# A change to a kernel

A Trainium2 kernel in raw Bass. Each change is traced through the code before it is run; then its result is given, and at the end why.

## The inputs

From the reference program:

~~~python
D_MODEL = 2048
BATCH = 1
SEQ = 256
DEPTH = 1
HG_HEADS = 8
HG_KDIM = 128
HG_VDIM = 128
HG_QF = HG_HEADS * HG_KDIM
HG_WIDTH = HG_HEADS * HG_VDIM
HG_CHUNK = 64
AT_HEADS = 16
AT_KV_HEADS = 2
AT_HEAD_DIM = 64
AT_GROUP = AT_HEADS // AT_KV_HEADS
AT_WIDTH = AT_HEADS * AT_HEAD_DIM
AT_KV_WIDTH = AT_KV_HEADS * AT_HEAD_DIM
WINDOW = 128
BLOCK = 128
D_FF = 4 * D_MODEL
EPS = 1e-6
SPLIT_SIZES = (HG_QF, HG_QF, HG_WIDTH, HG_WIDTH, AT_WIDTH, AT_KV_WIDTH, AT_KV_WIDTH, D_MODEL, D_MODEL)
D_IN = sum(SPLIT_SIZES)
N_DIFF_HEADS = 8
DIFF_QK_DIM = 64
DIFF_V_DIM = 2 * DIFF_QK_DIM
N_DSA_HEADS = 8
DSA_HEAD_DIM = 128
N_IDX_HEADS = 16
IDX_DIM = 64
INDEX_TOPK = 256
D_FF_2 = ((8 * D_MODEL // 3 + 255) // 256) * 256
ROPE_THETA = 500000.0
ROPE_FRACTION = 4
Q_BLOCK = 128
ADA_CHUNKS = 6
RMS_EPS = 1e-6
DIFF_Q = N_DIFF_HEADS * 2 * DIFF_QK_DIM
DIFF_K = N_DIFF_HEADS * 2 * DIFF_QK_DIM
DIFF_V = N_DIFF_HEADS * DIFF_V_DIM
DSA_Q = N_DSA_HEADS * DSA_HEAD_DIM
IDX_K = IDX_DIM
def setup_inputs(seed=0):
    out = dict(first_inputs(seed))
    for name, value in second_inputs(seed + 1).items():
        if name != "x":
            out[name + "_2"] = value
    return out
def setup_inputs(seed=0):
    import zlib
    import numpy as np
    out = dict(_drawn_inputs(seed))
    spreads = {}
    factors = {'q_norm': 3.48,
     'k_norm': 3.366,
     'sinks': 6.792,
     'g_attn_pre_2': 3.259,
     'g_attn_post_2': 4.676,
     'g_ffn_pre_2': 3.479,
     'g_ffn_post_2': 4.841,
     'lambda_q1_2': 64.0,
     'lambda_k1_2': 200.0,
     'lambda_q2_2': 4.103,
     'g_diff_sub_2': 5.543}
    for name, (base, spread) in spreads.items():
        noise = np.random.default_rng([zlib.crc32(name.encode()), seed]).standard_normal(out[name].shape)
        drawn = base * np.exp(spread * noise) if base else spread * noise
        out[name] = __import__('jax').numpy.asarray(drawn.astype(out[name].dtype))
    for name, factor in factors.items():
        out[name] = (out[name] * factor).astype(out[name].dtype)
    return out
~~~

## The kernel

This version passes the check below. Parts that the changes do not touch are left out, as marked.

~~~python
from contextlib import ExitStack
import numpy as np
import concourse.bass as bass
from concourse import mybir
F32 = mybir.dt.float32
F32R = mybir.dt.float32r
I32 = mybir.dt.int32
ACT = mybir.ActivationFunctionType
ALU = mybir.AluOpType
AX = mybir.AxisListType
P = 128
T = 256
D = 2048
# ... lines 14 to 19 left out
QT = (slice(0, P), slice(P, SC))
# ... lines 21 to 23 left out
C_NMIX, C_NFFN, C_GAPRE, C_GAPOST, C_GFPRE, C_GFPOST, C_C, C_LB, C_HG, C_GD, C_QN, C_KN = (
# ... lines 25 to 29 left out
    def __init__(self, before, steps, wide=None):
# ... lines 31 to 74 left out
def build(nc, x, norm_mix, w_in, lb_logits, hg_norm, q_norm, k_norm, sinks, w_hg_out, w_at_out,
# ... lines 76 to 84 left out
    with ctx:
# ... lines 86 to 107 left out
        x_back = at("x_back", [P, 2, D], F32, 96)
        mix_rows = at("mix_rows", [P, 2, D], F32, 124)
        f_rows = at("f_rows", [P, 2, D], F32, 124)
        ff_rows = at("ff_rows", [P, 2, D], F32, 156)
# ... lines 112 to 121 left out
        spread_in = [(at("spread_in0", [52, 1024], F32, 168), slice(0, 1024)),
                     (at("spread_in1", [52, 256], F32, 122.5), slice(1024, 1280))]
# ... lines 124 to 165 left out
        row_root = [sm_cols[:, 178 + 2 * i:180 + 2 * i] for i in range(5)]
# ... lines 167 to 198 left out
        def sem(name):
            if name not in sems:
                sems[name] = ctx.enter_context(nc.semaphore(name))
            return sems[name]
# ... lines 203 to 210 left out
        block = ctx.enter_context(nc.Block())
# ... lines 212 to 216 left out
        @block.sync
        def _(sp):
# ... lines 219 to 321 left out
            for q in range(4):
                sp.wait_ge(sem("row_updated"), 8 + q + 1)
                sp.dma_start(out[0, 0:P, 512 * q:512 * q + 512], x_back[:, 0, 512 * q:512 * q + 512]
# ... lines 325 to 328 left out
        R_OUT, R_A, R_MIXED, R_F, R_FF = range(5)
# ... lines 330 to 342 left out
        def half(m):
            return slice(64 * (m % 2), 64 * (m % 2) + 64)
        def vsems(name):
            return {s: sem(f"{name}_{s}") for s in (
# ... lines 347 to 362 left out
        @block.tensor
        def _(pe):
# ... lines 365 to 388 left out
            def across(a, p, panels, b, lhs, split=None, after={}, apart=0):
# ... lines 390 to 394 left out
                def tokens(h, i):
                    slot = (2 * p + h) % WH_SLOTS
                    sums = ps[:, b + i, :]
                    for kk in range(2):
                        k = 2 * h + kk
                        hi, lo = lhs(k, i * P), lhs(k, T + i * P)
                        w = slice(512 * kk, 512 * kk + 512)
# ... lines 402 to 459 left out
            def pair_sums(ns, b, part=None):
                for n in part or ns:
                    _, kind, row, _ = pair_norms[n]
# ... lines 463 to 884 left out
        @block.scalar
        def _(act):
            def feed(h, dp):
# ... lines 888 to 893 left out
                nc.scalar.activation(wh[:, h % WH_SLOTS, :], raw[:, slot, HALF * q:HALF * (q + 1)], ACT.Copy
# ... lines 895 to 918 left out
            def copy_halves(t, dt, p_end, dp, widths=(P, P, P, P)):
                last = len(widths) - 1
                for n, m in enumerate(widths):
# ... lines 922 to 926 left out
                    nc.scalar.activation(te[0:m, n, :], ps[0:m, bank(t, n), T:2 * T], ACT.Copy
# ... lines 928 to 937 left out
            def row_roots(i, count, tokens=slice(0, 2)):
                act.wait_ge(sem("row_reduced"), count)
                nc.scalar.activation(row_root[i][:, tokens], row_sum[i][:, tokens], ACT.Sqrt, bias=eps, scale=1.0 / D
                                     ).then_inc(sem("row_rooted"), 1)
            FIRST, OTHERS = slice(0, 1), slice(1, 2)
            def ffn_high(q):
                for k in range(4 * q, 4 * q + 4):
                    act.wait_ge(sem("rows_turned"), k // 2 + 1)
                    nc.scalar.activation(hs[:, k, 0:T], ps[:, (4, 5, 6, 7, 0, 1, 2, 3)[k // 2], k % 2 * T:k % 2 * T + T],
                                         ACT.Copy, scale=cols[:, C_NFFN + k:C_NFFN + k + 1]
# ... lines 948 to 959 left out
            def hs_high(f, j):
                for k in (2 * j, 2 * j + 1):
                    act.wait_ge(sem("hs_value"), ND * f + k + 1)
                    nc.scalar.activation(hs[:, k, 0:T], ts[:, k % 4, :], ACT.Copy).then_inc(sem("hs_hi"), 1)
            def rows_out(a, p_end, b, dst, d):
                for r in range(2):
# ... lines 966 to 969 left out
                    nc.scalar.activation(dst[:, r, 512 * d:512 * d + 512], ps[:, b + r, :], ACT.Copy
# ... lines 971 to 978 left out
            def pair_roots(ns, b):
# ... lines 980 to 982 left out
                nc.scalar.activation(rstd[0:20, 1, :], ps[0:20, b, 0:T], ACT.Sqrt, bias=eps[0:20, :],
                                     scale=1.0 / 64).then_inc(sem("set_rooted"), 1)
# ... lines 985 to 989 left out
            for t in range(2):
# ... lines 991 to 993 left out
                if t == 0:
                    act.wait_ge(sem("vectors_turned"), 1)
                    nc.scalar.activation(cols[:, 0:ND], ps[:, 3, 0:ND], ACT.Copy).then_inc(sem("cols_ready"), 1)
            act.wait_ge(sem("x_squared"), 2)
            nc.scalar.activation(x_root, x_sum, ACT.Sqrt, bias=eps, scale=1.0 / D).then_inc(sem("x_rooted"), 1)
            def first_high(j):
                act.wait_ge(sem("xn_turned"), j + 1)
                for a in range(2):
                    k = 2 * j + a
                    nc.scalar.activation(hs[:, k, 0:T], ps[:, 4 + j % 4, a * T:(a + 1) * T], ACT.Copy,
                                         scale=cols[:, C_NMIX + k:C_NMIX + k + 1]).then_inc(sem("hs_hi"), 1)
# ... lines 1005 to 1013 left out
            def trig_table(w):
# ... lines 1015 to 1018 left out
                nc.scalar.activation(trig[:, w, 0, :], trig[:, w, 0, :], ACT.Sin, bias=half_pi, scale=-1.0
                                     ).then_inc(sem("trig_made"), 1)
            for s in range(2):
                for h in range(8):
# ... lines 1023 to 1025 left out
                    if (s, h) == (0, 6):
                        act.wait_ge(sem("vectors_turned"), 2)
                        nc.scalar.activation(cols[:, ND:NCOL], ps[:, 4, P + ND:P + NCOL], ACT.Copy
                                             ).then_inc(sem("cols_ready"), 1)
                        nc.scalar.activation(bada, ps[:, 4, 0:96], ACT.Copy).then_inc(sem("cols_ready"), 1)
# ... lines 1031 to 1043 left out
            def hg_values(d):
                for i in range(2):
# ... lines 1046 to 1049 left out
                    nc.scalar.activation(z[:, Z_HI + 4 * d:Z_HI + 4 * d + 4, i * P:(i + 1) * P],
                                         ps[:, 4 * d + i, :].rearrange("p (h c) -> p h c", h=4), ACT.Copy
# ... lines 1052 to 1056 left out
            def hg_exps(lo, n, shifted):
                b = slice(lo % 4, lo % 4 + n)
                act.wait_ge(sem("hg_shifted"), shifted)
                nc.scalar.activation(eb[:, b, :], ea[:, b, :], ACT.Exp, scale=-1.0).then_inc(sem("hg_exp"), 1)
                nc.scalar.activation(ec[:, b, :], cum[:, lo:lo + n, :], ACT.Exp).then_inc(sem("hg_exp"), 1)
                nc.scalar.activation(ea[:, b, :], ea[:, b, :], ACT.Exp).then_inc(sem("hg_exp"), 1)
                nc.scalar.activation(ed[:, b, :], ed[:, b, :], ACT.Exp, scale=-1.0).then_inc(sem("hg_exp"), 1)
# ... lines 1064 to 1066 left out
            for s in range(6, 11):
                for h in range(8):
# ... lines 1069 to 1089 left out
                    if (s, h) == (9, 4):
                        act.wait_ge(sem("spread_in"), 32)
                        for part, cols_ in spread_in:
                            nc.scalar.activation(spread[:, cols_], part[:], ACT.Copy
# ... lines 1094 to 1099 left out
            def keys_out(t0, n, count, b):
                act.wait_ge(sem("keys_doubled"), count)
                nc.scalar.activation(z[:, t0:t0 + n, :], ps[:, b, 0:n * T].rearrange("p (a t) -> p a t", a=n),
                                     ACT.Copy).then_inc(sem("keys_ready"), 1)
            def hg_token(h):
# ... lines 1105 to 1107 left out
                nc.scalar.activation(tok[:, h % 2, :, :], ps[:, 4, 0:T].rearrange("p (a c) -> p a c", a=2),
                                     ACT.Copy).then_inc(sem("hg_tok"), 1)
# ... lines 1110 to 1120 left out
            def swa_pt(u):
                if u >= 2:
                    act.wait_ge(SWA["mixed"], 2 * (u - 1))
                for j in range(2):
                    act.wait_ge(SWA["turned"], 2 * u + j + 1)
                    nc.scalar.activation(pt1[:, 2 * (u % 2) + j, :], ps[:, 6 + j, 0:3 * P], ACT.Copy
                                         ).then_inc(SWA["pt_ready"], 1)
            def swa_high(u):
                act.wait_ge(sem("ohg_lo"), 8)
                act.wait_ge(SWA["mixed"], 2 * (u + 1))
                nc.scalar.activation(oat[:, u, 0:T], ps[:, 6, 0:T], ACT.Copy).then_inc(SWA["out_hi"], 1)
            def heads_of_first(n):
# ... lines 1133 to 1145 left out
                if n == 24:
                    act.wait_ge(sem("v_turned"), 1)
                    nc.scalar.activation(vt1[:], ps[:, 7, 0:2 * P].rearrange("p (a c) -> p a c", a=2), ACT.Copy
                                         ).then_inc(sem("v_ready"), 1)
                if n == 28:
                    for h in range(8):
                        act.wait_ge(sem("hg_gated"), h // 2 + 1)
                        nc.scalar.activation(ohg[:, h, 0:T], z[:, Z_HI + h, :], ACT.Copy).then_inc(sem("ohg_hi"), 1)
# ... lines 1154 to 1159 left out
            def gates_out(s):
                if s:
                    act.wait_ge(sem("gate_stored"), 16 * s)
                for i in range(2):
# ... lines 1164 to 1167 left out
                    nc.scalar.activation(gs[:, i, :], ps[:, (2, 0)[s % 2] + i, :], ACT.Copy
# ... lines 1169 to 1186 left out
            def mixed_high(q):
                for k in range(4 * q, 4 * q + 4):
                    act.wait_ge(sem("mixed_turned"), k // 2 + 1)
                    nc.scalar.activation(hs[:, k, 0:T], ps[:, (4, 0)[q % 2] + k % 4 // 2, k % 2 * T:k % 2 * T + T], ACT.Copy
# ... lines 1191 to 1208 left out
            def hidden(c):
                for s in range(4):
                    p, t = LF1.panel + 4 * s, LF1.step + 4 * c + s
                    for h in range(8):
                        feed(2 * p + h + 4, 32 * c)
                        if (c, s) == (0, 0):
# ... lines 1215 to 1219 left out
                            if h == 5:
                                act.wait_ge(sem("norm_summed"), 1)
                                nc.scalar.activation(rstd[:, 0, :], ps[:, bank(LF1.step + 1, 0), 0:T], ACT.Copy
                                                     ).then_inc(sem("rooted"), 1)
                    copy_halves(t, 0, p + 4, 32 * c)
                    for n in range(4):
                        act.wait_ge(sem("ff_value"), 16 * c + 4 * s + n + 1)
                        nc.scalar.activation(ff[:, 4 * s + n, 0:T], ts[:, n, :], ACT.Copy
# ... lines 1228 to 1233 left out
            def down(c):
                for d in range(4):
                    p = LF1.panel + 16 + 4 * d
                    for h in range(8):
# ... lines 1238 to 1240 left out
                        if (c, d, h) == (3, 3, 7):
                            row_square(8 * R_A + 7, R_A, x_rows, 3, 1, across_summed, 40)
                            row_roots(R_A, 3, OTHERS)
# ... lines 1244 to 1285 left out
            def dsa_pt(u):
                if u >= 2:
                    act.wait_ge(DSA["mixed"], 2 * (u - 1))
                for j in range(2):
                    act.wait_ge(DSA["turned"], 2 * u + j + 1)
                    nc.scalar.activation(pt1[:, 2 * (u % 2) + j, :], ps[:, 6 + j, 0:3 * P], ACT.Copy
                                         ).then_inc(DSA["pt_ready"], 1)
            def dsa_high(u):
                act.wait_ge(DSA["mixed"], 2 * (u + 1))
                nc.scalar.activation(z[:, Z_SQ + 2 * u:Z_SQ + 2 * u + 2, :],
                                     ps[:, 6, :].rearrange("p (a t) -> p a t", a=2), ACT.Copy
                                     ).then_inc(DSA["out_hi"], 1)
            def diff_pt(u):
# ... lines 1299 to 1302 left out
                nc.scalar.activation(pt1[:, u % 2, :], ps[:, 6, 0:3 * P], ACT.Copy).then_inc(DIFF["pt_ready"], 1)
            def diff_high(u):
                act.wait_ge(DIFF["mixed"], u + 1)
                nc.scalar.activation(z[:, Z_DV + u, :], ps[:, 7, 0:T], ACT.Copy).then_inc(DIFF["out_hi"], 1)
            def attention_high(tiles):
                for j in tiles:
                    src = z[:, (Z_SQ if j < 8 else Z_DV - 8) + j, :]
                    nc.scalar.activation(hs[:, j, 0:T], src, ACT.Copy).then_inc(sem("hs_hi"), 1)
            def heads_of_second(n):
                if n == 25:
                    keys_out(Z_IK, 1, 2, 7)
                    act.wait_ge(sem("v_turned"), 2)
                    nc.scalar.activation(vts[:], ps[:, 6, 0:2 * P].rearrange("p (a c) -> p a c", a=2), ACT.Copy
                                         ).then_inc(sem("v_ready"), 1)
                    nc.scalar.activation(iw, ps[:, 6, 2 * P:2 * P + 32].rearrange("p (a c) -> p a c", a=2), ACT.Copy,
                                         scale=1.0 / 32).then_inc(sem("v_ready"), 1)
# ... lines 1319 to 1347 left out
                if n == 90:
                    act.wait_ge(sem("spread_in"), 48)
                    nc.scalar.activation(spread[:], spread_in2[:], ACT.Copy).then_inc(sem("spread_loaded"), 1)
# ... lines 1351 to 1360 left out
                if n == 98:
                    act.wait_ge(DIFF["turned"], 8)
                    act.dma_start(x_back[:], spill_v).then_inc(sem("xt_reloaded"), 16)
# ... lines 1364 to 1374 left out
            def narrow_out(i):
                for n in range(4):
# ... lines 1377 to 1380 left out
                    nc.scalar.activation(z[:, narrow_tile(i, n), :], ps[:, n, 0:T], ACT.Copy
# ... lines 1382 to 1389 left out
            def values_out(d):
                act.wait_ge(sem("rope_done"), 18)
                for i in range(2):
# ... lines 1393 to 1396 left out
                    nc.scalar.activation(vtd[:, i, 4 * d:4 * d + 4, :],
                                         ps[:, 2 * d + i, :].rearrange("p (h c) -> p h c", h=4), ACT.Copy
                                         ).then_inc(sem("v_ready"), 1)
            for d in range(2):
                p = L7V.panel + 4 * d
                for h in range(8):
                    if h == 7:
                        values_out(d)
                    feed(2 * p + h + 4, 0)
                    heads_of_second(2 * (p - L7.panel) + h)
            for s in range(4):
                p = L8A.panel + 2 * s
                for h in range(4):
                    feed(2 * p + h + 4, 0)
                    heads_of_second(2 * (p - L7.panel) + h)
                if s == 0:
                    act.wait_ge(DIFF["scored"], 16)
                rows_out(40 + s, p + 2, 2 * (s % 2), mix_rows, s)
            for s in range(4):
                p = L8B.panel + 2 * s
                for h in range(4 if s < 3 else 0):
                    feed(2 * p + h + 4, 0)
                    if s and h == 1:
                        row_squares(R_MIXED, mix_rows, s - 1, across_summed, 38 + 2 * s)
            last = 8 * R_MIXED
            row_squares(R_MIXED, mix_rows, 2, across_summed, 44)
            row_square(last + 6, R_MIXED, mix_rows, 3, 0, across_summed, 47)
            row_roots(R_MIXED, 4, FIRST)
            feed(2 * LF2.panel, 0)
            for d in range(4):
                row_square(last + 7 + d, R_F, x_back, d, 0, sem("row_updated"), d + 1)
            row_square(last + 11, R_MIXED, mix_rows, 3, 1, across_summed, 48)
            row_roots(R_MIXED, 5, OTHERS)
            feed(2 * LF2.panel + 1, 0)
            row_roots(R_F, 6, FIRST)
            for d in range(4):
                row_square(last + 12 + d, R_F, x_back, d, 1, sem("row_updated"), d + 5)
            row_roots(R_F, 7, OTHERS)
            hs_high(1, 0)
            hs_high(1, 1)
            feed(2 * LF2.panel + 2, 0)
            hs_high(1, 2)
            feed(2 * LF2.panel + 3, 0)
            def gated(p, t, u):
                for h in range(8):
                    feed(2 * p + h + 4, 0)
                    if u[0] + u[1] == 0 and h < 5:
                        hs_high(1, 3 + h)
                copy_halves(t, 0, p + 4, 0)
                for n in range(2):
                    act.wait_ge(tile_summed, 4 * t + n + 9)
                    nc.scalar.activation(gt[:, n, :], ts[:, n, :], ACT.Silu).then_inc(sem("silu_ready"), 1)
                for n in range(2):
                    act.wait_ge(sem("ff2_value"), u[0] + u[1] + n + 1)
                    nc.scalar.activation(ff[:, u[1] + n, 0:T], ts[:, 2 + n, :], ACT.Copy).then_inc(sem("ff2_hi"), 1)
            for c in range(2):
                for s in range(8):
                    gated(LF2.panel + 48 * c + 4 * s, LF2.step + 8 * c + s, (16 * c, 2 * s))
                for d in range(4):
                    p = LF2.panel + 48 * c + 32 + 4 * d
                    for h in range(8):
                        feed(2 * p + h + 4, 0)
                        if (c, d, h) == (1, 2, 0):
                            act.wait_ge(sem("gain_ready"), 2)
                            act.dma_start(row_spill[1].rearrange("(j p) -> p j", p=P), gf, allow_slow_non_contiguous=True
                                          ).then_inc(sem("row_spilled"), 16)
                        if (c, d, h) == (1, 3, 0):
                            act.wait_ge(sem("row_spilled"), 32)
                            act.dma_start(gf_row[:], row_spill[1:2, :].to_broadcast([P, D])
                                          ).then_inc(sem("row_loaded"), 16)
                    if c == 0:
                        rows_out(48 + d, p + 4, 2 * d, ff_rows, d)
            for s in range(6):
                gated(LF2.panel + 96 + 4 * s, LF2.step + 16 + s, (32, 2 * s))
            nc.scalar.activation(m8[:, 0, 0:1], eps, ACT.Sqrt)
            for d in range(4):
                p = LF2.panel + 120 + 3 * d
                for h in range(6):
                    feed(2 * p + h + 4, 0)
                    if d and h == 1:
                        row_squares(R_FF, ff_rows, d - 1, across_summed, 54 + 2 * d)
            row_square(8 * R_FF + 6, R_FF, ff_rows, 3, 0, across_summed, 63)
            row_roots(R_FF, 8, FIRST)
# ... lines 1480 to 1486 stand in the diff
        def _(dve):
            chain = [0]
            def link(ins):
                chain[0] += 1
                ins.then_inc(sem("dve_chain"), 1)
                dve.wait_ge(sem("dve_chain"), chain[0])
                return ins
            def feed(h, dp):
                if h >= N_HALVES:
                    return
                slot, q = (h // 2) % RAW_SLOTS, h % 2
                dve.wait_ge(wh_ready, h + 2 * dp + 1)
                nc.vector.tensor_tensor(wl[:, h % WH_SLOTS, :], raw[:, slot, HALF * q:HALF * (q + 1)],
                                        wh[:, h % WH_SLOTS, :], ALU.subtract).then_inc(wl_ready, 1)
                at_half = h + 2 * dp - 4
                if at_half in ADA_FOLDED:
                    ada_fold(ADA_FOLDED[at_half])
                if at_half in ADA_CLOSED:
                    ada_close(ADA_CLOSED[at_half])
                if at_half in ADA_ADDED:
                    ada_add(ADA_ADDED[at_half] // 16, ADA_ADDED[at_half] % 16)
            def ada_add(chunk, k):
                dve.wait_ge(ada_loaded[k % 4], 64 * chunk + 16 * (k // 4 + 1))
                if k == 0:
                    dve.wait_ge(ada_folded, chunk + 1)
                    ins = nc.vector.tensor_scalar(ada_acc[:], ada_ring[0], csil[:, 0:1], None, ALU.mult)
                else:
                    dve.wait_ge(ada_used, 16 * chunk + k + 4)
                    ins = nc.vector.scalar_tensor_tensor(out=ada_acc[:], in0=ada_ring[k % 4], scalar=csil[:, k:k + 1],
                                                         in1=ada_acc[:], op0=ALU.mult, op1=ALU.add)
                ins.then_inc(ada_used, 1)
            def ada_fold(chunk):
                dve.wait_ge(ada_used, 16 * chunk + 20)
                if chunk:
                    dve.wait_ge(ada_spilled, 16 * chunk)
                link(nc.vector.transpose(ada_turned[:], ada_acc[:]))
                nc.vector.tensor_reduce(ada_part[:].rearrange("p i j -> p j i"),
                                        ada_turned[:].rearrange("p (j i c) -> p j i c", i=4, c=32), AX.X, ALU.add
                                        ).then_inc(ada_folded, 1)
            def ada_close(chunk):
                dve.wait_ge(ada_back, 64 * (chunk + 1))
                sums = mod[:, 8 * chunk:8 * chunk + 8]
                link(nc.vector.tensor_reduce(sums, ada_quarters[:].rearrange("p r j -> p j r"), AX.X, ALU.add))
                nc.vector.tensor_tensor(sums, sums, bada[:, 8 * chunk:8 * chunk + 8], ALU.add).then_inc(ada_read, 1)
            def total(t, dt, n, dst, m=P, inc=1):
                dve.wait_ge(half_copied, 4 * (t + dt) + n + 1)
                nc.vector.tensor_tensor(dst, ps[0:m, bank(t, n), 0:T], te[0:m, n, :], ALU.add
                                        ).then_inc(tile_summed, inc)
            def summed(t, dt, n):
                dve.wait_ge(tile_summed, 4 * (t + dt) + n + 9)
            def ffn_low(q):
                for k in range(4 * q, 4 * q + 4):
                    dve.wait_ge(sem("hs_hi"), ND * FILL_FFN + k + 1)
                    nc.vector.scalar_tensor_tensor(
                        out=hs[:, k, T:2 * T], in0=ps[:, (4, 5, 6, 7, 0, 1, 2, 3)[k // 2], k % 2 * T:k % 2 * T + T],
                        scalar=cols[:, C_NFFN + k:C_NFFN + k + 1], in1=hs[:, k, 0:T],
                        op0=ALU.mult, op1=ALU.subtract).then_inc(sem("hs_lo"), 1)
            def last_steps():
                for d in range(4):
                    for h in range(8):
                        feed(2 * L4.panel + 8 * d + h + 4, 0)
                        if (d, h) == (0, 3):
                            mixed_low(3)
                        if d == 3 and h in (3, 5):
                            ffn_low(h // 2 - 1)
                    if d == 0:
                        dve.wait_ge(sem("xt_reloaded"), 16)
                    rows_add(18 + d, L4.panel + 4 * d + 4, (4, 6, 0, 2)[d], x_rows, x_rows, d)
            def hs_low(fill, j):
                for k in (2 * j, 2 * j + 1):
                    dve.wait_ge(sem("hs_hi"), ND * fill + k + 1)
                    nc.vector.tensor_tensor(hs[:, k, T:2 * T], ts[:, k % 4, :], hs[:, k, 0:T], ALU.subtract
                                            ).then_inc(sem("hs_lo"), 1)
            def row_add(a, p_end, b, dst, src, d, r):
                if r == 0:
                    dve.wait_ge(across_done, a + 1)
                else:
                    dve.wait_ge(half_used, 2 * p_end + 4)
                c = slice(512 * d, 512 * d + 512)
                nc.vector.tensor_tensor(dst[:, r, c], src[:, r, c], ps[:, b + r, :], ALU.add).then_inc(across_summed, 1)
# ... lines 1567 to 1569 left out
            def rows_gain(y, row, d, r, count):
                dve.wait_ge(sem("row_squared"), count)
                c = slice(512 * d, 512 * d + 512)
                nc.vector.tensor_tensor(y[:, r, c], y[:, r, c], row[:, c], ALU.mult).then_inc(sem("row_gained"), 1)
            def rows_reduce(i, squares, tokens=slice(0, 2)):
                dve.wait_ge(sem("row_squared"), squares)
                nc.vector.tensor_reduce(row_sum[i][:, tokens], row_sq[i].rearrange("p (r d) -> p r d", r=2)[:, tokens, :],
                                        AX.X, ALU.add).then_inc(sem("row_reduced"), 1)
            def rows_invert(i, count, tokens=slice(0, 2)):
                dve.wait_ge(sem("row_rooted"), count)
                link(nc.vector.reciprocal(row_root[i][:, tokens], row_root[i][:, tokens]))
            FIRST, OTHERS = slice(0, 1), slice(1, 2)
            FILLS = [(R_A, x_rows, a_rows, a1, mod[:, 0:ND], FILL_A), (R_F, x_back, f_rows, a2, mod[:, 48:48 + ND], FILL_F)]
            def rows_normed(f, q, r):
                i, src, dst, _, _, _ = FILLS[f]
                c = slice(512 * q, 512 * q + 512)
                nc.vector.tensor_scalar(dst[:, r, c], src[:, r, c], row_root[i][:, r:r + 1], None, ALU.mult
                                        ).then_inc(sem("rows_normed"), 1)
            def rows_value(f, j):
                _, _, _, gain, shift, fill = FILLS[f]
                dve.wait_ge(sem("rows_turned"), 8 * f + j + 9)
                for k in (2 * j, 2 * j + 1):
                    if k >= 4:
                        dve.wait_ge(sem("hs_lo"), ND * fill + k - 3)
                    nc.vector.tensor_scalar(ts[:, k % 4, :], ps[:, 4 * f + j % 4, (k % 2) * T:(k % 2 + 1) * T],
                                            gain[:, k:k + 1], shift[:, k:k + 1], ALU.mult, ALU.add
# ... lines 1596 to 1616 left out
            def pair_invert(ns):
                dve.wait_ge(sem("set_rooted"), PN_SETS.index(ns) + 1)
                link(nc.vector.reciprocal(rstd[0:20, 1, :], rstd[0:20, 1, :]))
# ... lines 1620 to 1622 left out
            def pair_scale(ns, banks, part=None):
                for i, n in enumerate(ns):
                    if part is not None and n not in part:
                        continue
                    t0, _, _, gain = pair_norms[n]
# ... lines 1628 to 1641 left out
            link(nc.vector.reciprocal(x_root, x_root))
            def first_normed(q):
                c = slice(512 * q, 512 * q + 512)
# ... lines 1645 to 1664 left out
            def setup_first():
# ... lines 1666 to 1670 left out
                link(nc.vector.tensor_reduce(lamd, lam_in[:, 0:2, :], AX.X, ALU.add))
                link(nc.vector.tensor_scalar(gdiff, feat(C_GD), 1.0 - lam_init, None, ALU.mult))
                nc.vector.tensor_scalar(qgain, feat(C_QN), 0.125, None, ALU.mult).then_inc(sem("setup_values"), 1)
            def setup_second():
                dve.wait_ge(sem("setup_funcs"), 3)
                link(nc.vector.reciprocal(omlb, lbc))
                link(nc.vector.tensor_tensor(lbc, lbc, omlb, ALU.mult))
                link(nc.vector.tensor_tensor(lbc, lbc, lbc, ALU.subtract))
                link(nc.vector.tensor_scalar(omlb, lbc, -1.0, 1.0, ALU.mult, ALU.add))
                link(nc.vector.tensor_tensor(neglam, lame[:, 1:2], lame[:, 0:1], ALU.subtract))
                link(nc.vector.tensor_scalar(neglam, neglam, -lam_init, None, ALU.add))
# ... lines 1682 to 1689 left out
            def angles(w):
# ... lines 1691 to 1694 left out
                link(nc.vector.tensor_scalar(rnd[:], ang[:], float(1 / two_pi), magic, ALU.mult, ALU.add))
                link(nc.vector.tensor_scalar(rnd[:], rnd[:], -magic, None, ALU.add))
                for c in parts:
                    link(nc.vector.scalar_tensor_tensor(out=ang[:], in0=rnd[:], scalar=-c, in1=ang[:],
                                                        op0=ALU.mult, op1=ALU.add))
# ... lines 1700 to 1729 left out
            def hg_shift(lo, n):
                b = slice(lo % 4, lo % 4 + n)
# ... lines 1732 to 1736 left out
            def hg_decay(lo, n, exps):
                b = slice(lo % 4, lo % 4 + n)
# ... lines 1739 to 1747 left out
            for s in range(6, 11):
                for h in range(8):
# ... lines 1750 to 1753 left out
                    if (s, h) == (6, 3):
                        dve.wait_ge(sem("hg_func"), 1)
                        for j in range(8):
                            f = z[:, Z_HF + j, :]
                            nc.vector.tensor_scalar(f, f, omlb[:, j:j + 1], lbc[:, j:j + 1], ALU.mult, ALU.add
                                                    ).then_inc(sem("hg_forget"), 1)
                    if (s, h) == (7, 2):
                        dve.wait_ge(sem("hg_func"), 3)
                        k8 = z[:, Z_HF:Z_HF + 8, :]
                        nc.vector.tensor_scalar(k8, k8, -1.0, 1.0, ALU.mult, ALU.add).then_inc(sem("hg_key"), 1)
                        dve.wait_ge(sem("masks_loaded"), 48)
                    if s == 7 and h in (3, 4, 5, 6):
                        for j in (2 * h - 6, 2 * h - 5):
                            nc.vector.tensor_tensor_scan(cum[:, j, :], scan1[:], cum[:, j, :], 0.0, ALU.mult, ALU.add
# ... lines 1768 to 1789 left out
            def hg_advance(h):
                dve.wait_ge(sem("hg_kv"), 2 * h + 2)
                for c in range(3):
# ... lines 1793 to 1795 left out
                    else:
                        dve.wait_ge(sem("hg_state"), 3 * h + c)
                        ins = nc.vector.scalar_tensor_tensor(
                            out=st[:, h % 2, c, :], in0=st[:, h % 2, c - 1, :],
                            scalar=dl[:, h % 4, c:c + 1], in1=kv, op0=ALU.mult, op1=ALU.add)
# ... lines 1801 to 1804 left out
            def swa_mask(u):
# ... lines 1806 to 1809 left out
                for j, m in enumerate(heads):
                    dve.wait_ge(SWA["scored"], 2 * u + j + 1)
                    slope = float(np.float32(2.0) ** np.float32(-8.0 * (4 * g + m + 1) / 16))
                    nc.vector.scalar_tensor_tensor(out=smw1[:, b, j, :], in0=mask[:], scalar=-slope,
                                                   in1=ps[:, 4 + j, 0:SC], op0=ALU.mult, op1=ALU.add
# ... lines 1815 to 1825 left out
            def swa_weigh(u):
                b = u % 4
                dve.wait_ge(SWA["expd"], 5 * (u + 1))
                link(nc.vector.tensor_tensor(su4[:, b, :], su4[:, b, :], es4[:, b, :], ALU.add))
                link(nc.vector.reciprocal(rs4[:, b, :], su4[:, b, :]))
# ... lines 1831 to 1903 left out
            def outputs(q):
# ... lines 1905 to 1915 left out
                for r in range(2):
# ... lines 1917 to 1919 left out
                    nc.vector.tensor_tensor(mixed_rows[:, q % 2, r, :], gate_part[:, r, :], gate_rows[1][:, r, :], ALU.add
# ... lines 1921 to 1924 left out
            def ffn_up(c):
                for s in range(4):
                    p, t = LF1.panel + 4 * s, LF1.step + 4 * c + s
                    u = 4 * s
                    for h in range(8):
# ... lines 1930 to 1932 left out
                        if (c, s, h) == (0, 0, 2):
                            rows_reduce(R_OUT, 8 * R_OUT + 8)
                            rows_invert(R_OUT, 1)
                            for i in range(2):
                                nc.vector.tensor_scalar(turned_r[:, i, :], ident[:], row_root[R_OUT][:, i:i + 1], None,
# ... lines 1938 to 1967 left out
            def modulate(dst, m0, c0, one):
                link(nc.vector.scalar_tensor_tensor(out=dst, in0=mod[:, m0:m0 + ND], scalar=one,
                                                    in1=cols[:, c0:c0 + ND], op0=ALU.add, op1=ALU.mult))
# ... lines 1971 to 1976 left out
            rows_invert(R_A, 2, FIRST)
# ... lines 1978 to 1982 left out
            rows_reduce(R_A, 8 * R_A + 8, OTHERS)
            rows_invert(R_A, 3, OTHERS)
# ... lines 1985 to 1996 left out
            def rope_add(r):
                t0, n, _ = ropes[r]
                dve.wait_ge(sem("rope_cos"), r + 1)
                nc.vector.tensor_tensor(z[:, t0:t0 + n, :], z[:, t0:t0 + n, :], ts[:, 2 * (r % 2):2 * (r % 2) + n, :],
                                        ALU.add).then_inc(sem("rope_done"), 1)
            def index_add(i):
                dve.wait_ge(sem("idx_relu"), i + 1)
                for qt in range(2):
                    if i:
                        dve.wait_ge(sem("idx_added"), 2 * i + qt - 1)
                    nc.vector.scalar_tensor_tensor(out=sc[:, QT[qt]], in0=rl[:, i % 4, QT[qt]],
                                                   scalar=iw[:, qt, i:i + 1], in1=sc[:, QT[qt]],
                                                   op0=ALU.mult, op1=ALU.add).then_inc(sem("idx_added"), 1)
# ... lines 2010 to 2024 left out
            def select():
                dve.wait_ge(picked, TOPK // 2)
                link(nc.vector.tensor_scalar(sc[:], sc[:], TAKEN / 1.5, -NEG, ALU.is_le, ALU.mult))
                link(nc.vector.scalar_tensor_tensor(out=selm[:], in0=sc[:], scalar=NEG, in1=mask[:],
                                                    op0=ALU.add, op1=ALU.add))
            def mask_and_max(v, u, scale, add):
                b = u % 4
                for j in range(2):
                    dve.wait_ge(v["scored"], 2 * u + j + 1)
                    nc.vector.scalar_tensor_tensor(out=smw1[:, b, j, :], in0=ps[:, 4 + j, 0:SC], scalar=scale,
                                                   in1=add[:], op0=ALU.mult, op1=ALU.add).then_inc(v["masked"], 1)
# ... lines 2036 to 2042 left out
            def dsa_weigh(u):
                b = u % 4
                dve.wait_ge(DSA["expd"], 4 * (u + 1))
                link(nc.vector.reciprocal(rs4[:, b, :], su4[:, b, :]))
# ... lines 2047 to 2057 left out
            def diff_weigh(u):
                b = u % 4
                dve.wait_ge(DIFF["expd"], 4 * (u + 1))
                link(nc.vector.reciprocal(rs4[:, b, :], su4[:, b, :]))
# ... lines 2062 to 2066 left out
                for qt in range(2):
                    p1, p2 = smw1[:, b, 0, QT[qt]], smw1[:, b, 1, QT[qt]]
                    dve.wait_ge(DIFF["weighted"], 4 * u + qt + 1)
                    nc.vector.scalar_tensor_tensor(out=p1, in0=p1, scalar=rs4[:, b, qt:qt + 1], in1=p2,
                                                   op0=ALU.mult, op1=ALU.add).then_inc(DIFF["weighted"], 1)
# ... lines 2072 to 2123 left out
                else:
                    for n, (t0, m) in enumerate(((Z_SK, P), (Z_SV, P), (Z_IKW, 80))):
                        total(L7.step + s, 0, n, z[0:m, t0, :], m=m, inc=2 if m < P else 1)
            for n in range(24, 104):
                feed(2 * L7.panel + n + 4, 0)
                heads_of_second(n)
            def mixed_gain(d, r, count):
                rows_gain(mix_rows, ga_row, d, r, count)
            def mixed_into_x(r):
                for d in range(4):
                    c = slice(512 * d, 512 * d + 512)
                    dve.wait_ge(sem("row_gained"), 2 * d + r + 1)
                    nc.vector.scalar_tensor_tensor(out=x_back[:, r, c], in0=mix_rows[:, r, c],
                                                   scalar=row_root[R_MIXED][:, r:r + 1], in1=x_back[:, r, c],
                                                   op0=ALU.mult, op1=ALU.add).then_inc(sem("row_updated"), 1)
            last = 8 * R_MIXED
            for s in range(3):
                p = L8B.panel + 2 * s
                for h in range(4):
                    feed(2 * p + h + 4, 0)
                    if s and h == 2:
                        if s == 1:
                            dve.wait_ge(sem("row_loaded"), 16)
                        for r in range(2):
                            mixed_gain(s - 1, r, last + 2 * s - 1 + r)
                dve.wait_ge(across_copied, 2 * s + 2)
                rows_add(44 + s, p + 2, 2 * s, mix_rows, mix_rows, s)
            for r in range(2):
                mixed_gain(2, r, last + 5 + r)
            dve.wait_ge(across_copied, 8)
            row_add(47, LF2.panel, 6, mix_rows, mix_rows, 3, 0)
            rows_reduce(R_MIXED, last + 7, FIRST)
            mixed_gain(3, 0, last + 7)
            rows_invert(R_MIXED, 4, FIRST)
            dve.wait_ge(sem("xt_reloaded"), 32)
            mixed_into_x(0)
            row_add(47, LF2.panel, 6, mix_rows, mix_rows, 3, 1)
            feed(2 * LF2.panel, 0)
            rows_reduce(R_MIXED, last + 12, OTHERS)
            mixed_gain(3, 1, last + 12)
            rows_invert(R_MIXED, 5, OTHERS)
            rows_reduce(R_F, last + 11, FIRST)
            mixed_into_x(1)
            rows_invert(R_F, 6, FIRST)
            rows_normed(1, 0, 0)
            rows_normed(1, 1, 0)
            rows_reduce(R_F, last + 16, OTHERS)
            rows_normed(1, 2, 0)
            rows_normed(1, 3, 0)
            rows_invert(R_F, 7, OTHERS)
            rows_fill(1, 2 * LF2.panel + 2, late=2 * LF2.panel + 1)
            def gated(p, t, u):
                for h in range(8):
                    feed(2 * p + h + 4, 0)
                    if u[0] + u[1] == 0:
                        rows_fill_on(1, h)
                for n in range(4):
                    total(t, 0, n, ts[:, n, :])
                for n in range(2):
                    dve.wait_ge(sem("silu_ready"), u[0] + u[1] + n + 1)
                    summed(t, 0, 2 + n)
                    nc.vector.tensor_tensor(ts[:, 2 + n, :], ts[:, 2 + n, :], gt[:, n, :], ALU.mult
                                            ).then_inc(sem("ff2_value"), 1)
                for n in range(2):
                    dve.wait_ge(sem("ff2_hi"), u[0] + u[1] + n + 1)
                    nc.vector.tensor_tensor(ff[:, u[1] + n, T:2 * T], ts[:, 2 + n, :], ff[:, u[1] + n, 0:T],
                                            ALU.subtract).then_inc(sem("ff2_lo"), 1)
            for c in range(2):
                for s in range(8):
                    gated(LF2.panel + 48 * c + 4 * s, LF2.step + 8 * c + s, (16 * c, 2 * s))
                for d in range(4):
                    p = LF2.panel + 48 * c + 32 + 4 * d
                    for h in range(8):
                        feed(2 * p + h + 4, 0)
                        if (c, d, h) == (1, 1, 0):
                            dve.wait_ge(ada_read, 12)
                            modulate(gf, 80, C_GFPOST, 0.0)
                            nc.vector.memset(row_sum[R_FF], 0.0).then_inc(sem("gain_ready"), 1)
                    if c:
                        dve.wait_ge(across_copied, 8 + 2 * d + 2)
# ... lines 2204 to 2211 stand in the diff
                                                   scalar=row_root[R_FF][:, r:r + 1], in1=x_back[:, r, c],
                                                   op0=ALU.mult, op1=ALU.add).then_inc(sem("row_updated"), 1)
            last = 8 * R_FF
            for d in range(4):
                p = LF2.panel + 120 + 3 * d
                for h in range(6):
                    feed(2 * p + h + 4, 0)
                    if d and h == 2:
                        if d == 1:
                            dve.wait_ge(sem("row_loaded"), 32)
                        for r in range(2):
                            rows_gain(ff_rows, gf_row, d - 1, r, last + 2 * d - 1 + r)
                if d < 3:
                    rows_add(56 + d, p + 3, 2 * d, ff_rows, ff_rows, d)
            row_add(59, N_PANELS, 6, ff_rows, ff_rows, 3, 0)
            rows_reduce(R_FF, last + 7, FIRST)
            rows_gain(ff_rows, gf_row, 3, 0, last + 7)
            rows_invert(R_FF, 8, FIRST)
            ff_into_x(0)
# ... lines 2231 to 2238 stand in the diff
    p = np.arange(P)
    rot = np.zeros((P, 2, P), f32)
    invf = np.zeros((P, 2), f32)
    for w, width in enumerate((64, 128)):
        n = width // 4
        freq = np.float32(500000.0) ** (-(np.arange(0, n, 2, dtype=f32) / f32(n)))
        for m in range(P):
            d = m % width
            if d < n // 2:
                rot[m + n // 2, w, m] = 1.0
            elif d < n:
                rot[m - n // 2, w, m] = 1.0
            if d < n:
                invf[m, w] = freq[d % (n // 2)] * (-1.0 if d < n // 2 else 1.0)
    dist = np.concatenate([(qt * P + p)[:, None] - np.arange(KEYS[qt])[None, :] for qt in range(2)], axis=1)
    causal = np.where(dist >= 0, 0.0, NEG).astype(f32)
    alibi = np.where((dist >= 0) & (dist < 128), dist, 3e30).astype(f32)
    sel = np.zeros((P, 2, 38), f32)
    sel[:64, 0, 18] = sel[64:, 0, 19] = 1.0
    sel[:, 1, 18:20] = 0.5
    s, c = p[:, None], (np.arange(T) % P)[None, :]
    return dict(
        k_ident=np.eye(P, dtype=f32),
        k_dup=np.stack([(p[:, None] == 64 * h + p[None, :] % 64) for h in range(2)], axis=1).astype(f32),
        k_sel=sel, k_spread=((np.arange(52)[:, None] % 32) == np.arange(20 * 64)[None, :] // 64).astype(f32),
        k_rot=rot, k_invf=invf, k_alibi=alibi, k_causal=causal,
        k_hmask=((s <= c) & (s // 64 == c // 64)).astype(np.int32),
        k_scan=np.broadcast_to((np.arange(T) % 64 != 0).astype(f32), (P, T)).copy(),
    )
_INS = ["x", "norm_mix", "w_in", "lb_logits", "hg_norm", "q_norm", "k_norm", "sinks", "w_hg_out",
        "w_at_out", "w_out", "norm_ffn", "w_up", "w_down", "c_2", "positions_2", "w_ada_2", "b_ada_2",
        "g_attn_pre_2", "g_attn_post_2", "g_ffn_pre_2", "g_ffn_post_2", "w_in_2", "lambda_q1_2",
        "lambda_k1_2", "lambda_q2_2", "lambda_k2_2", "g_diff_sub_2", "w_o_2", "w_gate_2", "w_up_2",
        "w_down_2"]
def kernel(**inputs):
    import concourse.bacc as bacc
    from concourse.bass_utils import run_bass_kernel_spmd
    nc = bacc.Bacc("TRN2", target_bir_lowering=False, num_devices=1)
    data = {n: np.ascontiguousarray(inputs[n]) for n in _INS}
    data.update(constants())
    aps = [nc.dram_tensor(n, a.shape, mybir.dt.from_np(a.dtype), kind="ExternalInput").ap()
           for n, a in data.items()]
    out = nc.dram_tensor("out", (1, T, D), F32, kind="ExternalOutput").ap()
    build(nc, *aps, out)
    r = run_bass_kernel_spmd(nc, [data], core_ids=[0])
    return r.results[0]["out"]
~~~

## The check

Each version is built for the chip and then run in the instruction-level simulator with its race detector on. The run must end, and the outputs must be finite and agree with the reference within bounds. A version can fail by a data race, a semaphore race, a deadlock, NaN or inf, wrong values, a read of memory that it has not written, or a refusal by the build. The simulator fills memory that was never written with NaN and refuses most reads of bytes that still belong to an earlier tile.

## Change 1, to the kernel above

~~~diff
--- before.py
+++ after.py
@@ -1480,7 +1480,10 @@
             row_square(8 * R_FF + 7, R_FF, ff_rows, 3, 1, across_summed, 64)
             row_roots(R_FF, 9, OTHERS)
             for q in range(4):
-                act.wait_ge(sem("row_updated"), 12 + q + 1)
+                if q < 3:
+                    act.wait_ge(sem("row_updated"), 12 + q + 1)
+                else:
+                    act.wait_ge(sem("last_updated"), 1)
                 act.dma_start(out[0, P:T, 512 * q:512 * q + 512], x_back[:, 1, 512 * q:512 * q + 512]
                               ).then_inc(sem("out_stored"), 16)
         @block.vector
@@ -2204,8 +2207,8 @@
                         rows_add(52 + d, p + 4, 2 * d, ff_rows, ff_rows, d)
             for s in range(6):
                 gated(LF2.panel + 96 + 4 * s, LF2.step + 16 + s, (32, 2 * s))
-            def ff_into_x(r):
-                for d in range(4):
+            def ff_into_x(r, blocks=range(4)):
+                for d in blocks:
                     c = slice(512 * d, 512 * d + 512)
                     dve.wait_ge(sem("row_gained"), 8 + 2 * d + r + 1)
                     nc.vector.scalar_tensor_tensor(out=x_back[:, r, c], in0=ff_rows[:, r, c],
@@ -2231,8 +2234,18 @@
             row_add(59, N_PANELS, 6, ff_rows, ff_rows, 3, 1)
             rows_reduce(R_FF, last + 8, OTHERS)
             rows_gain(ff_rows, gf_row, 3, 1, last + 8)
-            rows_invert(R_FF, 9, OTHERS)
-            ff_into_x(1)
+            dve.wait_ge(sem("row_rooted"), 9)
+            nc.vector.reciprocal(row_root[R_FF][:, OTHERS], row_root[R_FF][:, OTHERS]).then_inc(sem("last_root"), 1)
+            dve.wait_ge(sem("last_root"), 1)
+            ff_into_x(1, range(3))
+        @block.gpsimd
+        def _(pool):
+            c = slice(1536, 2048)
+            pool.wait_ge(sem("row_gained"), 16)
+            pool.wait_ge(sem("last_root"), 1)
+            nc.gpsimd.scalar_tensor_tensor(out=x_back[:, 1, c], in0=ff_rows[:, 1, c],
+                                           scalar=row_root[R_FF][:, 1:2], in1=x_back[:, 1, c],
+                                           op0=ALU.mult, op1=ALU.add).then_inc(sem("last_updated"), 1)
     return nc
 def constants():
     f32 = np.float32
~~~

### Trace

1. The diff, in order.
- ACT tail: the store of q = 3 now waits on `last_updated` at 1 instead of `row_updated` at 16. Stores q = 0..2 keep their waits.
- `ff_into_x` gains a `blocks` argument, with default `range(4)`.
- DVE tail: `rows_invert(R_FF, 9, OTHERS)` becomes a wait on `row_rooted`, a reciprocal that increments `last_root`, and a wait on it. `ff_into_x(1)` now covers blocks 0..2.
- A new GpSimd block updates `x_back[:, 1, 1536:2048]` from `ff_rows`, `row_root[R_FF][:, 1:2]` and `x_back`. It increments `last_updated`.

2. Do the ACT waits at 13, 14 and 15 still get met? `mixed_into_x(0)` and `mixed_into_x(1)` give `row_updated` 4 + 4 = 8. `ff_into_x(0)` takes the default `range(4)` and brings it to 12. `ff_into_x(1, range(3))` gives 13, 14, 15. The ACT waits are `12 + q + 1` for q = 0, 1, 2, which is 13, 14, 15. Block d is the (13 + d)th increment, all from DVE, whose queue is strict FIFO by the Trainium skill's TensorE page. Each store therefore follows the update of its own 512 columns.

3. Does anyone else need 16? The SP loop waits `8 + q + 1`, which is 9..12, and reads row half 0. The ACT row squares of R_F use `d + 1` and `d + 5`, at most 8. The SP lines after the first store are left out. Printed lines show no remaining wait at 16.

4. `last_updated` has one increment, from the Pool instruction itself, and one waiter at 1. The Trainium skill's GPSIMD page says a write instruction completes when the data has landed in SBUF on all eight cores. The q = 3 DMA therefore reads finished bytes.

5. The root count. `row_roots` runs once for R_OUT (wait 1 in `rows_invert`), twice for R_A (2, 3), twice for R_MIXED (4, 5), twice for R_F (6, 7) and twice for R_FF (8, 9). `row_rooted` = 9 is the OTHERS root of R_FF. The replaced helper waited on the same number, so that wait did not disappear with it. The reciprocal reads and writes `sm_cols[:, 187:188]`, since `178 + 2 * 4 = 186` starts `row_root[R_FF]`.

6. The removed `link` also incremented `dve_chain` and waited on it. The counter is a Python list advanced only in `link`, and no later `link` follows the new reciprocal. One fewer increment leaves no expected value short. The same-engine read-after-write needs a semaphore between reciprocal and scalar operand. `dve.wait_ge(sem("last_root"), 1)` supplies it before `ff_into_x(1, range(3))`. Pool has its own wait on the same semaphore, whose only increment is this one.

7. Does Pool see the final `ff_rows[:, 1, 1536:2048]`? Increments of `row_gained`: the mixed gains for d = 0..2 give 6, (3,0) and (3,1) bring 8. The R_FF gains for d - 1 = 0, 1, 2 give 14, (3,0) gives 15 and (3,1) gives 16. The Pool wait at 16 is exactly the last gain, on the block Pool reads. DVE's `ff_into_x` for d = 2, r = 1 waits `8 + 4 + 1 + 1 = 14`, already met. For r = 0, d = 3 it waits 15, also met before the (3,1) gain is issued.

8. Could ACT still read that block while the gain or Pool changes things? `row_square(8 * R_FF + 7, ..., 3, 1, ...)` reads ungained `ff_rows`. `rows_gain(..., last + 8)` waits on `row_squared` at 40, all five sets of eight. The gain follows the square, and Pool follows the gain.

9. Pool reads and overwrites `x_back[:, 1, 1536:2048]` without waiting on `row_updated`. Are its earlier accesses ordered? The last writer is `mixed_into_x(1)`, d = 3, which gives `row_updated` 8. ACT's `row_square(last + 15, R_F, x_back, 3, 1, row_updated, 8)` waits for it, and DVE's `rows_reduce(R_F, last + 16, OTHERS)` waits for that square. The reload DMA into `x_back` is before it, by `xt_reloaded` at 32. All later gains on DVE, including the 16th, come after that wait. The path to Pool is complete.

10. Other readers of that block: `rows_normed(1, 3, 1)` on DVE reads `x_back[:, 1, 1536:2048]`. Its results feed the turns, `rows_value` waits on `rows_turned`, and those values feed the matmuls whose sums DVE later waits for. The exact `rows_fill` lines are left out, yet the fill cannot be consumed without them. The read ends long before gain 16.

11. Do the concurrent accesses overlap? DVE's three tail updates cover columns 0..1535 of half 1, Pool columns 1536..2047. ACT stores 0..2 read 0..1535, SP stores read half 0. The scalar at column 187 is read by both engines and written by none after `last_root`. The shared port pair between DVE and Pool blocks one engine; by the Trainium skill's SBUF page this delays and does not alter data.

12. Could the waits form a cycle? Pool waits only on DVE, ACT q = 3 waits only on Pool, and DVE waits on neither after `row_rooted` 9. ACT issues `row_roots(R_FF, 9, OTHERS)` before its store loop. No cycle arises.

13. Pool operands: both tensors and the scalar come from SBUF, fp32, all 128 partitions starting at 0, one row block of 512 elements. No PSUM operand is involved. The arithmetic is the same multiply then add, on the same operands, so the values match. The Trainium skill does not say whether this scalar-tensor-tensor form is accepted on Pool; that remains the one open point for the build. `c`, `x_back`, `ff_rows` and `row_root` are visible in the enclosing `build`; the new `c` is local. No other `@block.gpsimd` is printed. Two more semaphores join the lazy table; the full number is not printed.

14. Forecast: the counts close at 9, 15, 16 and 1. The riskiest new access is Pool's in-place update of `x_back[:, 1, 1536:2048]`, closed by `pool.wait_ge(sem("row_gained"), 16)` together with the earlier `rows_reduce(R_F, last + 16, OTHERS)`. The remaining doubt is a build refusal of the Pool instruction, for which no printed line gives grounds. The version should pass.

Verdict before the run: it passes the check (chance of passing: 71 in 100).

### Result

The version was refused by the build.

~~~text
ValueError: I-25089: Engine Pool is invalid for TensorScalarPtr instruction. Must be DVE. A scalar_tensor_tensor runs only on the Vector engine (DVE), and the compiler refuses the program. Use nc.vector.scalar_tensor_tensor
  line 2295, in kernel: build(nc, *aps, out)
  line 2241, in build: @block.gpsimd
  line 2246, in _: nc.gpsimd.scalar_tensor_tensor(out=x_back[:, 1, c], in0=ff_rows[:, 1, c],
~~~

## Trying a fix

The message says that a `scalar_tensor_tensor` becomes a TensorScalarPtr instruction, which the build accepts only on DVE. Change 1 issues one at line 2246, `nc.gpsimd.scalar_tensor_tensor(...)`; step 13 left its acceptance open. It is the only such call printed for Pool. A repair that keeps columns 1536:2048 on Pool has to compute `ff_rows` times the root plus `x_back` with other instructions. Two `tensor_tensor` calls do that: a product written over `ff_rows[:, 1, c]`, whose square and gain are finished, then a sum into `x_back`. The root is given as a broadcast tensor, since a pointer scalar could meet the same refusal. The sum reads what the product wrote, so a wait goes between them; `last_updated` then ends at 2, which ACT must await.

~~~diff
--- before.py
+++ after.py
@@ -1484,5 +1484,5 @@
                     act.wait_ge(sem("row_updated"), 12 + q + 1)
                 else:
-                    act.wait_ge(sem("last_updated"), 1)
+                    act.wait_ge(sem("last_updated"), 2)
                 act.dma_start(out[0, P:T, 512 * q:512 * q + 512], x_back[:, 1, 512 * q:512 * q + 512]
                               ).then_inc(sem("out_stored"), 16)
@@ -2244,7 +2244,10 @@
             pool.wait_ge(sem("row_gained"), 16)
             pool.wait_ge(sem("last_root"), 1)
-            nc.gpsimd.scalar_tensor_tensor(out=x_back[:, 1, c], in0=ff_rows[:, 1, c],
-                                           scalar=row_root[R_FF][:, 1:2], in1=x_back[:, 1, c],
-                                           op0=ALU.mult, op1=ALU.add).then_inc(sem("last_updated"), 1)
+            nc.gpsimd.tensor_tensor(ff_rows[:, 1, c], ff_rows[:, 1, c],
+                                    row_root[R_FF][:, 1:2].to_broadcast([P, 512]), ALU.mult
+                                    ).then_inc(sem("last_updated"), 1)
+            pool.wait_ge(sem("last_updated"), 1)
+            nc.gpsimd.tensor_tensor(x_back[:, 1, c], x_back[:, 1, c], ff_rows[:, 1, c], ALU.add
+                                    ).then_inc(sem("last_updated"), 2 - 1)
     return nc
 def constants():
~~~

Both Pool instructions are now `tensor_tensor`, so the refused form is gone. The product increments `last_updated` to 1, Pool waits for it, and the sum brings it to 2 before ACT stores q = 3. No semaphore or buffer is added, and multiply then add keeps the arithmetic. The new risks are the zero-step broadcast of an SBUF column as a Pool operand and a race that the refusal hid; both look small, so a pass is expected. Chance of passing: 85 in 100.

The patched version passed the check.

The run confirms that the build accepts both Pool `tensor_tensor` calls, the broadcast root included, and that the order holds in the simulator; the patched version was not run on a chip. The patch cures the fault for the check. Pool now issues two instructions with a wait between them and overwrites its block of `ff_rows`. Whether a `tensor_scalar` with a pointer scalar would be refused on Pool, as the reasoning before the patch feared, was not tested.

## Why change 1 failed

The rule that decides the case is which engine may carry an instruction form, and it comes from the build's message. No semaphore order or arithmetic is involved, because the refusal comes before any run. Before the change the same fused update of this block was issued on `nc.vector` by `ff_into_x(1)`, the engine that the build accepts for it.

On a chip. The build refuses this version, so no program exists and nothing reaches a chip.

The trace in hindsight. Step 13 raised the deciding question, whether Pool accepts this form, and left it open. Step 14 then found that "no printed line gives grounds" for a refusal and turned the open point into a pass. Placement, partitions and PSUM were checked, but not the engine support of the instruction itself. The other printed `scalar_tensor_tensor` calls are issued as `nc.vector`, for example in `mixed_into_x` and `ff_into_x`, and this was the first printed compute call on `nc.gpsimd`. That is a warning, not a proof, but it made legality the largest risk. For an elementwise form on that engine, the Trainium skill's GPSIMD page offers the `tensor_tensor` add.

Step 13 also states that Pool's values match DVE's. The fused form never ran on Pool; the patched version shows only that a separate multiply and add keep the outputs within bounds. The counts 9, 15 and 16, the column 187 and the ordering through `row_squared` 40 recount correctly; `last_updated` would end at 1 in the change, which never ran, and ends at 2 in the patched version.

To carry over. When a change moves an instruction to another engine, check first that this exact instruction form exists there, ahead of counting semaphores. By the build's message a fused `scalar_tensor_tensor` runs only on the Vector engine, so on `nc.gpsimd` it is refused, while plain `tensor_tensor` calls for the multiply and the add are accepted.
